# A change to a kernel

A Trainium2 kernel in raw Bass. Each change is traced through the code before it is run; then its result is given, and at the end why.

## The inputs

From the reference program:

~~~python
D_MODEL = 1024
BATCH = 1
SEQ = 1024
DEPTH = 1
DEC_BATCH = 8
DEC_SEQ = 4
PAST_LEN = 4096
PAGE_SIZE = 128
HEAD_DIM = 64
ATT_WIDTH = D_MODEL // 2
N_HEADS_A = ATT_WIDTH // HEAD_DIM
N_IDX_HEADS = 8
D_IDX = 64
IDX_ROPE = 32
ROPE_BASE = 10000.0
TOPK_MAX = 256
Q_BLOCK = 128
NUM_BUCKETS = 32
MAX_DISTANCE = 128
SSM_WIDTH = D_MODEL // 2
SSM_HEAD_DIM = 64
SSM_HEADS = SSM_WIDTH // SSM_HEAD_DIM
SSM_GROUPS = 2
D_STATE = 128
CONV_W = 4
CONV_CH = SSM_WIDTH + 2 * SSM_GROUPS * D_STATE
CHUNK = 128
MIX_WIDTH = ATT_WIDTH + SSM_WIDTH
EPS = 1e-6
SPLIT_WIDTHS = (ATT_WIDTH, ATT_WIDTH, ATT_WIDTH, ATT_WIDTH, N_IDX_HEADS * D_IDX, D_IDX, N_IDX_HEADS, SSM_WIDTH, CONV_CH, SSM_HEADS)
IN_COLS = sum(SPLIT_WIDTHS)
kernel_name = "hymba_dsa_ssd_sandwich_step"
_drawn_inputs = setup_inputs
def setup_inputs(seed: int = 0) -> dict:
    key = jax.random.key(seed)
    ks = jax.random.split(key, 20)
    f32 = jnp.float32
    n_pages = PAST_LEN // PAGE_SIZE
    n_pool = (5 * DEC_BATCH * n_pages + 3) // 4
    def nrm(k, shape, s):
        return jax.random.normal(k, shape, f32) * s
    dt0 = jnp.exp(jax.random.uniform(ks[12], (DEPTH, SSM_HEADS), f32, math.log(1e-3), math.log(1e-1)))
    return {
        "x_prompt": nrm(ks[0], (BATCH, SEQ, D_MODEL), 1.0),
        "x_sample": nrm(ks[1], (DEC_BATCH, DEC_SEQ, D_MODEL), 1.0),
        "cache_k": nrm(ks[2], (DEPTH, n_pool, PAGE_SIZE, N_HEADS_A, HEAD_DIM), 1.0),
        "cache_v": nrm(ks[3], (DEPTH, n_pool, PAGE_SIZE, N_HEADS_A, HEAD_DIM), 1.0),
        "cache_kidx": nrm(ks[4], (DEPTH, n_pool, PAGE_SIZE, D_IDX), 1.0),
        "state_ssm": nrm(ks[5], (DEPTH, DEC_BATCH, SSM_HEADS, SSM_HEAD_DIM, D_STATE), 0.5),
        "state_conv": nrm(ks[6], (DEPTH, DEC_BATCH, CONV_W - 1, CONV_CH), 1.0),
        "page_table": jax.random.permutation(ks[7], n_pool)[:DEC_BATCH * n_pages].reshape(DEC_BATCH, n_pages).astype(jnp.int32),
        "g_pre": 1.0 + nrm(ks[8], (DEPTH, D_MODEL), 0.05),
        "w_in": nrm(ks[9], (DEPTH, D_MODEL, IN_COLS), D_MODEL ** -0.5),
        "conv_w": nrm(ks[10], (DEPTH, CONV_W, CONV_CH), CONV_W ** -0.5),
        "conv_b": nrm(ks[11], (DEPTH, CONV_CH), 0.02),
        "dt_bias": dt0 + jnp.log(-jnp.expm1(-dt0)),
        "a_log": jnp.log(jax.random.uniform(ks[13], (DEPTH, SSM_HEADS), f32, 1.0, 16.0)),
        "d_skip": 1.0 + nrm(ks[14], (DEPTH, SSM_HEADS), 0.1),
        "g_ssm": 1.0 + nrm(ks[15], (DEPTH, SSM_WIDTH), 0.05),
        "w_out": nrm(ks[16], (DEPTH, MIX_WIDTH, D_MODEL), MIX_WIDTH ** -0.5),
        "g_post": 1.0 + nrm(ks[17], (DEPTH, D_MODEL), 0.05),
        "rel_bias": nrm(ks[18], (NUM_BUCKETS, N_HEADS_A), 0.5),
    }
def setup_inputs(seed=0):
    import zlib
    import numpy as np
    out = dict(_drawn_inputs(seed))
    spreads = {}
    factors = {}
    for name, (base, spread) in spreads.items():
        noise = np.random.default_rng([zlib.crc32(name.encode()), seed]).standard_normal(out[name].shape)
        drawn = base * np.exp(spread * noise) if base else spread * noise
        out[name] = __import__('jax').numpy.asarray(drawn.astype(out[name].dtype))
    for name, factor in factors.items():
        out[name] = (out[name] * factor).astype(out[name].dtype)
    return out
~~~

## The kernel

This version passes the check below. Parts that the changes do not touch are left out, as marked.

~~~python
from contextlib import ExitStack
import numpy as np
import concourse.bass as bass
from concourse import mybir
F32 = mybir.dt.float32
F16 = mybir.dt.float16
U32 = mybir.dt.uint32
I32 = mybir.dt.int32
ALU = mybir.AluOpType
ACT = mybir.ActivationFunctionType
X_AXIS = mybir.AxisListType.X
P = 128
D_MODEL = 1024
SEQ = 1024
BD, TD = 8, 4
NS = BD * TD
ROWS = SEQ + NS
NT = SEQ // P
PAST, PAGE = 4096, 128
NPAGE = PAST // PAGE
H, DH = 8, 64
# ... lines 22 to 24 left out
AW = H * DH
# ... lines 26 to 28 left out
KT = D_MODEL // P
# ... lines 30 to 35 left out
NG = 8
# ... lines 37 to 40 left out
def shape_constants():
# ... lines 42 to 74 left out
    for d in range(TD):
        s[f"dist{d}"] = (same & (t[None] - t[:, None] == d)).astype(f)
    r = np.arange(2 * P)
    s["rep"] = (np.arange(NS)[:, None] == (r // H)[None]).astype(f)
    c["small"] = np.concatenate([s[n] for n in SMALL], 1).astype(f)
    rr = np.arange(P)
# ... lines 81 to 87 stand in the diff
def small_at(name):
    at = 0
    for n, w in SMALL.items():
        if n == name:
            return at, at + w
        at += w
def build(nc, i, o):
    offs = [P * (n * (n + 1) // 2) for n in range(NT + 1)]
    proj = o["proj"]
    w_v = i["w_in"][0].rearrange("(k p) n -> p k n", p=P)
    zs = nc.dram_tensor("z_gate", [ROWS, 512], F32, kind="Internal").ap()
# ... lines 99 to 105 stand in the diff
    V = nc.vector
    with ExitStack() as ctx:
        def sb(name, shape, dt=F32):
            return ctx.enter_context(nc.sbuf_tensor(name, shape, dt))
# ... lines 110 to 114 left out
        XB = sb("XB", [P, 9 * 1024])
        R2 = sb("R2", [P, 8192])
        QIT = sb("QIT", [P, 4, SEQ])
        KIT = sb("KIT", [P, ROWS])
        SC = sb("scores", [P, offs[NT]])
        WK = sb("WK", [P, 4096])
        ident = sb("ident_sb", [P, P])
        upto = sb("upto_sb", [P, P])
        after = sb("after_sb", [P, P])
        negdiag = sb("negdiag_sb", [P, P])
        rope = sb("rope_sb", [P, NT + 1, 64])
# ... lines 126 to 132 stand in the diff
        QITS = sb("QITS", [P, BD, 32])
        pidx = sb("pidx", [P, 4], U32)
# ... lines 135 to 148 left out
        qblk = sb("qblk", [P, 4, NS, 2])
        kTs = sb("kTs", [P, 4, NS])
# ... lines 151 to 158 stand in the diff
        drow = sb("drow", [P, 3, H])
        dtf = sb("dtf", [P, NT + 1, H])
        Adt = sb("Adt", [P, NT + 1, H])
        ps = ctx.enter_context(nc.psum_tensor("ps", [P, 8, 512], F32))
# ... lines 163 to 167 left out
        X = [WK[:, 2048 * n:2048 * n + 576].rearrange("p (h d) -> p h d", d=DH) for n in range(2)]
# ... lines 169 to 177 left out
        SS = XB[0:NS, 4096:4096 + KEYS]
        kits = [R2[:, 4096 * n:4096 * n + 4096].rearrange("p (t g) -> p t g", g=P) for n in range(2)]
        srelu = [WK[:, 2048 + 512 * n:2560 + 512 * n] for n in range(2)]
        QITf = QIT[:, :, :].rearrange("p c r -> p (c r)")
# ... lines 182 to 206 left out
        G = [hTf[:, 512 * n:512 * n + 512] for n in range(NG)]
        qT = Wf[:, 0:4096].rearrange("p (c r) -> p c r", c=4)
        kT = [Wf[:, 4096:8192].rearrange("p (c r) -> p c r", c=4), hTf[:, 4096:8192].rearrange("p (c r) -> p c r", c=4)]
        vN = XB[:, 0:4096].rearrange("p (t n) -> p t n", t=NT)
        qnat = XB[:, 4096:8192].rearrange("p (t n) -> p t n", t=NT)
        knat = [XB[:, a + 512 * n:a + 512 * n + 512] for a in (2048, 4096) for n in range(4)]
        gate = XB[:, 4096:8192].rearrange("p (t n) -> p t n", t=NT)
        near = WK[:, 0:2048].rearrange("p (h k) -> p h k", h=H)
        nearrev, flip = R2[:, 0:2048].rearrange("p (h k) -> p h k", h=H), R2[:, 2048:2176]
        aout = [WK[:, 3072 + 512 * n:3584 + 512 * n] for n in range(2)]
        lg, Pr, PT, MB = ([R2[:, 2048 * a + 1024 * n:2048 * a + 1024 * n + 1024] for n in range(2)] for a in range(4))
# ... lines 218 to 223 stand in the diff
        Pback = QITf[:, 2880:3392]
        Pnew = QITf[0:NS, 3392:3648]
# ... lines 226 to 231 stand in the diff
        cw = ropef[:, 32:72].rearrange("p (c w) -> p c w", c=8)
        st2 = ropef[:, 72:162].rearrange("p (s t) -> p s t", s=5)
        EX = ropef[:, 162:354].rearrange("p (a t h) -> p a t h", a=3, h=H)
        EXs = ropef[0:NS, 354:370].rearrange("p (a h) -> p a h", a=2)
        ones = KIT[:, 896:1024]
        acc = [R2[:, 2048 + ROWS * n:2048 + ROWS * (n + 1)] for n in range(2)]
# ... lines 238 to 252 left out
        YG = SC[:, :].rearrange("p (t n) -> p t n", t=NT + 1)
# ... lines 254 to 262 left out
        Xds = QITf[0:NS, 2368:2880]
        CTm = QITf[:, 3392:3904].rearrange("p (g b q) -> p g b q", g=2, b=BD)
        X2s = KIT[0:NS, 0:512]
        AdtX = KIT[0:NS, 512:1024]
        BNm = WK[0:NS, 2048:4096].rearrange("p (b n) -> p b n", b=BD)
# ... lines 268 to 275 stand in the diff
        s_const = sem("s_const")
        s_x = [sem(f"s_x{t}") for t in range(NT + 1)]
# ... lines 278 to 317 left out
        for_names = ("gn gnc gnst tn vn qkt qke gsl mb lg ex T pt pv "
# ... lines 319 to 325 stand in the diff
        s_pt16 = sem("s_pt16")
# ... lines 327 to 342 left out
        AUNITS = [(n, h) for n in range(NT) for h in range(H)]
# ... lines 344 to 351 stand in the diff
        with nc.Block() as block:
            @block.sync
            def _(sp):
                loads = [(ident, i["ident"]), (upto, i["upto"]), (after, i["after"]), (negdiag, i["negdiag"]),
# ... lines 356 to 363 left out
                for dst, src in loads:
                    dst = dst if isinstance(dst, bass.AP) else dst[tuple(slice(None) for _ in src.shape)]
                    sp.dma_start(dst, src).then_inc(s_const, 16)
                for g in range(2):
                    src = i["page_table"][4 * g:4 * g + 4, :].rearrange("b (n o) -> (b n) o", o=1)
                    sp.dma_start(ptab[:, g:g + 1], src).then_inc(s_const, 16)
                for t in range(NT + 1):
                    src = i["x_prompt"][0, t * P:(t + 1) * P, :] if t < NT else i["x_sample"].rearrange("b t d -> (b t) d")
# ... lines 372 to 383 left out
                for g in range(2):
                    src = wis[g * 16:(g + 1) * 16, :].rearrange("r (h o) -> (r h) o", o=1)
# ... lines 386 to 440 left out
            def _(pool):
                for t in range(NT + 1):
                    pool.wait_ge(s_rope, 5 * (t + 1))
                    dst = o["kidx_prompt"][0, 0, t * P:(t + 1) * P, :] if t < NT else o["kidx_sample"][0].rearrange("b t d -> (b t) d")
# ... lines 445 to 463 left out
            def _(pe):
# ... lines 465 to 514 left out
                for u, (n, h) in enumerate(UNITS):
                    if u >= 4:
                        pe.wait_ge(s_relu, u - 3)
                    pair, L = 2 * (u % 4), (n + 1) * P
# ... lines 519 to 769 left out
            def _(dve):
                V.memset(stat[:, :], 1.0).then_inc(s_ini, 1)
                V.memset(bis[:, :, :], 1.0).then_inc(s_ini, 1)
                for par, (k_rows, q_rows) in enumerate(zip(KITh, QITSh)):
                    rws = slice(DH * (1 - par), DH * (1 - par) + DH)
# ... lines 775 to 809 left out
                V.tensor_copy(SC[:, 0:P], negdiag[:, :]).then_inc(S_["cm"], 1)
                V.memset(SC[:, P:2 * P], 0.0).then_inc(S_["cm"], 1)
                V.tensor_copy(SC[:, 2 * P:3 * P], negdiag[:, :]).then_inc(S_["cm"], 1)
                V.memset(qblk[:, :, :, :], 0.0).then_inc(S_["sqz"], 1)
                for d in range(TD):
                    V.tensor_tensor(relc[:, d, :], relc[:, d, :], relc[:, TD, :], ALU.subtract).then_inc(S_["rc"], 1)
# ... lines 816 to 837 left out
                for u, (n, h) in enumerate(UNITS):
                    L = (n + 1) * P
# ... lines 840 to 856 left out
                for u in range(4):
# ... lines 858 to 863 left out
                    for n in range(4 * u, 4 * u + 4):
                        _, par, tc = SUNITS[n]
                        a = 64 * (u % 2) + 32 * tc + par
                        dst = SS[:, 0:PAST].rearrange("q (g s) -> q s g", g=NPAGE)[:, a:a + 31:2, :]
                        src = ps[0:NS, 6 + n % 2, :].rearrange("q (s g) -> q s g", g=NPAGE)
# ... lines 869 to 888 left out
                with dve.Fori(0, 2) as j:
                    for q in range(16):
# ... lines 891 to 897 left out
                        for k, n in enumerate(BLOCKS):
                            L = (n + 1) * P
# ... lines 900 to 939 left out
                V.tensor_scalar(slot31[:, :], ps[:, 6, 15 * NS:16 * NS], -1.0, None, ALU.add).then_inc(S_["s31"], 1)
# ... lines 941 to 968 left out
                for ct in range(8):
# ... lines 970 to 973 left out
                    if ct < len(BLOCKS):
                        k, n = ct, BLOCKS[ct]
                        L = (n + 1) * P
# ... lines 977 to 995 left out
        S_ = {n: sem("a_" + n) for n in dict.fromkeys(for_names.split()) if n not in FIRST}
        s_G = [sem(f"s_G{n}") for n in range(NG)]
        with nc.Block() as block:
            @block.sync
            def _(sp):
                sp.dma_start(nearrev, bass.AP(gnr.tensor, 0, [[1, P], [384, H], [1, 2 * P]])).then_inc(S_["tn"], 16)
                sp.dma_start(flip, i["flip"]).then_inc(S_["tn"], 16)
                for n, src in enumerate(("dt_bias", "a_log", "d_skip")):
                    sp.dma_start(drow[:, n, :], i[src].to_broadcast([P, H])).then_inc(S_["dr"], 16)
                for dst, src in ((qs_nat, proj[0, SEQ:ROWS, :]), (ks_nat, proj[1, SEQ:ROWS, :]), (vs_nat, proj[2, SEQ:ROWS, :]),
                                 (gs_nat, proj[3, SEQ:ROWS, :])):
                    sp.dma_start(dst, src).then_inc(S_["sq0"], 16)
                sp.wait_ge(S_["qkt"], 8)
                sp.dma_start(vN, proj[2, 0:SEQ, :].rearrange("(t p) n -> p t n", p=P)).then_inc(S_["vn"], 16)
# ... lines 1010 to 1016 stand in the diff
                        sp.wait_ge(S_["kq"], 2 * (q - 1))
                    sp.dma_start(qbc[q % 2], proj[0, SEQ + q:SEQ + q + 1, :].to_broadcast([P, AW])).then_inc(S_[f"qb{q % 2}"], 16)
                    if q % H == 4 and q > H:
                        block_io(done)
                        done += 1
                for n in range(done, NT):
# ... lines 1023 to 1028 stand in the diff
                for n in range(NT):
                    if n >= 2:
# ... lines 1031 to 1033 left out
                sp.dma_start(zt[0][0:NS, :], zs[SEQ:ROWS, :]).then_inc(S_["z0"], 16)
                sp.wait_ge(S_["kq"], 128)
# ... lines 1036 to 1043 left out
                sp.dma_start(zt[1], i["g_ssm"].to_broadcast([P, 512])).then_inc(S_["gsl2"], 16)
                sp.dma_start(gpost, i["g_post"].to_broadcast([P, D_MODEL])).then_inc(S_["gpl"], 16)
                sp.wait_ge(S_["hfo"], 16)
                ys = o["y_sample"].rearrange("b t d -> (b t) d")
                def load_x(t):
                    src = i["x_prompt"][0, t * P:(t + 1) * P, :] if t < NT else i["x_sample"].rearrange("b t d -> (b t) d")
# ... lines 1050 to 1056 stand in the diff
                    sp.wait_ge(S_["ofb"], t + 1)
                    sp.dma_start(o["y_prompt"][0, t * P:(t + 1) * P, :], fin[t % 2]).then_inc(S_[f"oo{t % 2}"], 16)
# ... lines 1059 to 1061 left out
                sp.dma_start(ys, fin[0][0:NS, :]).then_inc(S_["oo0"], 16)
# ... lines 1063 to 1066 left out
            def _(pool):
# ... lines 1068 to 1076 left out
                for u, (n, h) in enumerate(AUNITS):
                    L, par = (n + 1) * P, u % 2
# ... lines 1079 to 1101 left out
            def _(pe):
# ... lines 1103 to 1120 left out
                for c in range(4):
                    dst = ps[0:NS, 5, 0:2 * P].rearrange("k (q h) -> k q h", h=H)[:, :, 2 * c:2 * c + 2]
# ... lines 1123 to 1138 left out
                pe.wait_ge(S_["exd"], 2)
                pe.wait_ge(S_["avs"], 1)
                pe.wait_ge(S_["sm"], 3)
                def att_qk(u):
                    n, h = AUNITS[u]
                    L = (n + 1) * P
                    if u >= 2:
                        pe.wait_ge(S_["lg"], 2 * (u - 1))
                    for c in range(0, L, 512):
                        w = min(512, L - c)
                        ins = pe.matmul(ps[:, 2 * (u % 2) + c // 512, 0:w], qT[:, h // 2, n * P:(n + 1) * P],
                                        kT[h % 2][:, h // 2, c:c + w], start=True, stop=True)
# ... lines 1151 to 1173 stand in the diff
                    for half in range(2):
                        col = (half * NS + q) * H
# ... lines 1176 to 1192 stand in the diff
                    elif step == AT_LOGITS:
                        pe.wait_ge(S_["LsT"], 1)
                        for grp in range(2):
                            for half in range(2):
                                ins = pe.transpose(ps[:, 7, grp * 256 + half * P:grp * 256 + half * P + P],
# ... lines 1198 to 1205 left out
                    elif step == AT_BACKNEW:
                        pe.wait_ge(S_["PBe"], 1)
                        for grp in range(2):
                            ins = pe.transpose(ps[0:NS, 7, grp * P:(grp + 1) * P], SMx[:, grp, 256:288], ident[:, :])
# ... lines 1210 to 1218 stand in the diff
                pe.wait_ge(S_["tne"], 2)
                for step in range(NA + 3):
                    if step < NA:
                        att_qk(step)
                    if 2 <= step <= NA + 1:
                        att_T(step - 2)
                    if step >= 3:
                        att_pv(step - 3)
# ... lines 1227 to 1232 stand in the diff
                        pe.wait_ge(S_[f"cl{n}"], 16)
                    if n:
                        pe.wait_ge(S_["xTe"], 2 * n)
                    for c in range(4):
                        pe.transpose(ps[:, 6, c * P:(c + 1) * P], cv[:, c, c0:c0 + P], ident[:, :])
# ... lines 1238 to 1320 left out
                for c in range(4):
                    ins = pe.transpose(ps[:, 6, c * NS:(c + 1) * NS], YG[0:NS, NT, c * P:(c + 1) * P], ident[0:NS, 0:NS])
                ins.then_inc(S_["mts"], 1)
                pe.wait_ge(S_["mte"], 1)
# ... lines 1325 to 1351 stand in the diff
            @block.scalar
            def _(act):
                act.wait_ge(S_["tnm"], 1)
                for a in range(2):
                    nc.scalar.copy(near[:, 4 * a:4 * a + 4, :].rearrange("p h k -> p (h k)"),
                                   ps[:, 2 * a:2 * a + 2, :].rearrange("p a k -> p (a k)")).then_inc(S_["tne"], 1)
                for m in range(8):
                    act.wait_ge(S_["qkt"], m + 1)
                    for par in range(2):
                        rws = slice(DH * par, DH * par + DH)
                        nc.scalar.copy(kT[par][rws, :, m * P:(m + 1) * P],
                                       ps[rws, 4 + 2 * (m % 2), :].rearrange("p (c r) -> p c r", c=4)).then_inc(S_["qke"], 1)
# ... lines 1364 to 1372 left out
                nc.scalar.copy(kTs[:, :, :], ps[:, 7, 4 * NS:8 * NS].rearrange("p (c q) -> p c q", c=4)).then_inc(S_["sqe"], 1)
                nc.scalar.activation(gTs[:, :, :], ps[:, 7, 8 * NS:12 * NS].rearrange("p (c q) -> p c q", c=4), ACT.Silu).then_inc(S_["avs"], 1)
                act.wait_ge(S_["exm"], 1)
                nc.scalar.activation(EX.rearrange("p a t h -> p (a t h)"), ps[:, 6, 0:192], ACT.Exp).then_inc(S_["exd"], 1)
                nc.scalar.activation(EXs.rearrange("p a h -> p (a h)"), ps[0:NS, 6, 192:192 + 2 * H], ACT.Exp).then_inc(S_["exd"], 1)
                def soft(u):
                    n, h = AUNITS[u]
                    L = (n + 1) * P
# ... lines 1381 to 1393 stand in the diff
                        act.wait_ge(S_["smx"], 2)
                        for grp in range(2):
                            nc.scalar.activation(SMx[:, grp, :], SMx[:, grp, :], ACT.Exp, bias=smst[:, 1, grp:grp + 1],
                                                 accum_out=smst[:, 2, grp:grp + 1]).then_inc(S_["sme"], 1)
                    elif step == AT_BACK:
                        act.wait_ge(S_["PB"], 1)
                        nc.scalar.copy(Pback, ps[:, 7, :]).then_inc(S_["PBe"], 1)
# ... lines 1401 to 1406 stand in the diff
                for n in range(NT):
# ... lines 1408 to 1412 left out
                    nc.scalar.copy(xN[n % 2], ps[:, 6, :]).then_inc(S_["xTe"], 1)
                    nc.scalar.copy(BN[n % 2], ps[:, 2, 256:512]).then_inc(S_["xTe"], 1)
# ... lines 1415 to 1426 left out
                nc.scalar.copy(xNs, ps[0:NS, 6, :]).then_inc(S_["sc2"], 1)
                nc.scalar.copy(BNs, ps[0:NS, 2, 256:512]).then_inc(S_["sc2"], 1)
                nc.scalar.activation(segEs.rearrange("p h l -> p (h l)"), ps[0:NS, 1, 0:H * NS], ACT.Exp).then_inc(S_["sc2"], 1)
                nc.scalar.activation(cdP[:, :, :].rearrange("p j b -> p (j b)"), ps[:, 1, 256:256 + 4 * BD], ACT.Exp).then_inc(S_["cde"], 1)
                act.wait_ge(S_["stz"], 1)
                for n in range(NT + 1):
                    m = rows(n)
                    act.wait_ge(S_["yg"], n + 1)
                    nc.scalar.activation(segE[n % 2].rearrange("p h l -> p (h l)")[0:m, 0:512], YG[0:m, n, :], ACT.Square,
                                         accum_out=st2[0:m, 0, n:n + 1]).then_inc(S_["sq2"], 1)
                    act.wait_ge(S_["sq2"], n + 1)
                act.wait_ge(S_["rt2"], 2)
# ... lines 1439 to 1454 stand in the diff
                    nc.scalar.activation(fin[t % 2][0:m, :], ps[0:m, pair:pair + 2, :].rearrange("p a b -> p (a b)"), ACT.Square,
                                         accum_out=st2[0:m, 0, NT + 1 + t:NT + 2 + t]).then_inc(S_["osq"], 1)
# ... lines 1457 to 1459 left out
            def _(dve):
                hb = [P, NT + 1, H]
                for par in range(2):
                    V.memset(kT[par][DH * (1 - par):DH * (1 - par) + DH], 0.0).then_inc(S_["kz"], 1)
                V.memset(st2, 1.0).then_inc(S_["stz"], 1)
# ... lines 1465 to 1481 left out
                for d in range(TD):
                    dst = nb3 if d == 0 else nt3
# ... lines 1484 to 1494 left out
                for grp in range(2):
                    V.tensor_tensor(SMx[:, grp, 256:288], ps[:, 5, 256 + NS * grp:256 + NS * grp + NS], msk[:, grp, 0:NS], ALU.add).then_inc(S_["sm"], 1)
                def key_logits(q):
                    dve.wait_ge(S_[f"qb{q % 2}"], 16 * (q // 2 + 1))
                    if q:
                        dve.wait_ge(S_["Lr"], 2 * q)
                    for half in range(2):
                        n = 2 * q + half
                        dve.wait_ge(s_G[n % NG], 16 * (n // NG + 1))
                        V.tensor_tensor(prod[half], G[n % NG], qbc[q % 2], ALU.mult).then_inc(S_["kq"], 1)
                    for half in range(2):
# ... lines 1506 to 1516 stand in the diff
                                dve.wait_ge(S_["sm"], 5)
                            V.tensor_scalar(fmask, iota[:, :], msk[:, grp, NS:NS + 1], NEG, ALU.is_ge, ALU.mult).then_inc(S_["sm"], 1)
                            dve.wait_ge(S_["sm"], 4 + 2 * grp)
                            dve.wait_ge(S_["LT"], 1)
                            V.tensor_tensor(SMx[:, grp, 0:256], ps[:, 7, 256 * grp:256 * grp + 256], fmask, ALU.add).then_inc(S_["sm"], 1)
                        dve.wait_ge(S_["sm"], 7)
                        V.tensor_reduce(smst[:, 0, :], SMx, X_AXIS, ALU.max).then_inc(S_["smx"], 1)
                        dve.wait_ge(S_["smx"], 1)
                        V.tensor_scalar(smst[:, 1, :], smst[:, 0, :], -1.0, None, ALU.mult).then_inc(S_["smx"], 1)
                    elif step == AT_NORM:
                        dve.wait_ge(S_["sme"], 2)
                        V.reciprocal(smst[:, 3, :], smst[:, 2, :]).then_inc(S_["smr"], 1)
                        dve.wait_ge(S_["smr"], 1)
                        for grp in range(2):
# ... lines 1531 to 1545 stand in the diff
                        n, h = AUNITS[u]
                        L = (n + 1) * P
                        dve.wait_ge(S_["qk"], u + 1)
                        dve.wait_ge(S_["mb"], u + 1)
                        if u >= 2:
                            dve.wait_ge(S_["ex"], u - 1)
                        src = ps[:, 2 * (u % 2):2 * (u % 2) + 2, :].rearrange("p a b -> p (a b)")[:, 0:L]
# ... lines 1553 to 1556 left out
                        if u < NS:
                            q = u
# ... lines 1559 to 1574 stand in the diff
                        key_logits(step)
                    sample_part(step)
                def bc(v, m, w):
                    return v.rearrange("p (h o) -> p h o", o=1).to_broadcast([m, H, w])
                def hd(v):
                    return v.rearrange("p (h d) -> p h d", h=H)
                def seg_rhs(n):
                    if n:
                        dve.wait_ge(S_["seg"], n)
# ... lines 1584 to 1595 stand in the diff
                        seg_rhs(n + 1)
                    dve.wait_ge(S_["xTe"], 2 * n + 2)
                    if n >= 2:
                        dve.wait_ge(S_["st"], n - 1)
                    V.tensor_tensor(CBm[par], ps[:, 2, 0:256].rearrange("p (g l) -> p g l", g=2), upto[:, None, :].to_broadcast([P, 2, P]), ALU.mult).then_inc(S_["CBe"], 1)
# ... lines 1601 to 1688 left out
                for n in range(NT + 1):
                    m = rows(n)
                    V.scalar_tensor_tensor(YG[0:m, n, :], YG[0:m, n, :], st2[0:m, 4, n:n + 1], zt[1][0:m, :], ALU.mult, ALU.mult).then_inc(S_["gs2"], 1)
                def mix_evac(t):
# ... lines 1693 to 1699 stand in the diff
                    m, pair = rows(t), 2 + 2 * (t % 3)
                    if t + 1 < NT:
                        mix_evac(t + 1)
# ... lines 1703 to 1708 left out
                    V.tensor_tensor(fin[t % 2][0:m, :], fin[t % 2][0:m, :], xres[t % 4][0:m, :], ALU.add).then_inc(S_["ofb"], 1)
# ... lines 1710 to 1723 left out
    ins = {n[3:]: nc.dram_tensor(n, a.shape, mybir.dt.from_np(a.dtype), kind="ExternalInput").ap() for n, a in arrays.items()}
# ... lines 1725 to 1733 left out
~~~

## The check

Each version is built for the chip and then run in the instruction-level simulator with its race detector on. The run must end, and the outputs must be finite and agree with the reference within bounds. A version can fail by a data race, a semaphore race, a deadlock, NaN or inf, wrong values, a read of memory that it has not written, or a refusal by the build. The simulator fills memory that was never written with NaN and refuses most reads of bytes that still belong to an earlier tile.

## Change 1, to the kernel above

~~~diff
--- before.py
+++ after.py
@@ -81,7 +81,7 @@
     rb, rt = rr // 32, rr % 32 // H
     c["wselmask"] = np.stack([((4 * g + rb)[:, None] == b[None]) & (rt[:, None] == t[None]) for g in range(2)], 1).astype(f).reshape(P, 64)
     c["iota"] = np.tile(np.arange(256, dtype=f)[None], (P, 1))
-    c["iotap"] = np.concatenate([k[:, None], k[:, None] // 16 == np.arange(8)[None]], 1).astype(f)
+    c["iotap"] = np.concatenate([k[:, None], k[:, None] // 16 == np.arange(8)[None], k[:, None] % H == np.arange(H)[None]], 1).astype(f)
     return c
 SMALL = {"upto_s": NS, "after_s": NS, "all_s": NS, "newcausal": TD, "negother": NS, "bsel": BD,
          "dist0": NS, "dist1": NS, "dist2": NS, "dist3": NS, "rep": 2 * P}
@@ -99,7 +99,7 @@
     xbcs = nc.dram_tensor("xbc_t", [CONV_CH, ROWS], F32, kind="Internal").ap()
     slots = nc.dram_tensor("slot_rows", [NS, TOPK], U32, kind="Internal").ap()
     gnr = nc.dram_tensor("near_bias", [H, 384], F32, kind="Internal").ap()
-    atts = nc.dram_tensor("gated_attention", [SEQ, AW], F32, kind="Internal").ap()
+    atts = nc.dram_tensor("gated_attention_t", [AW, SEQ], F32, kind="Internal").ap().rearrange("(c p) r -> p c r", p=P)
     ckrows = i["cache_k"][0].rearrange("n s h d -> (n s) (h d)")
     cvrows = i["cache_v"][0].rearrange("n s h d -> (n s) (h d)")
     wis = nc.dram_tensor("wi_sample", [NS, H], F32, kind="Internal").ap()
@@ -126,7 +126,7 @@
         small = sb("small_sb", [NS, sum(SMALL.values())])
         wselmask = sb("wselmask_sb", [P, 2, NS])
         iota = sb("iota_sb", [P, 256])
-        iotap = sb("iotap_sb", [P, 9])
+        iotap = sb("iotap_sb", [P, 9 + H])
         stat = sb("stat", [P, 64])
         WI = sb("WI", [P, NT + 1, H])
         KD = sb("KD", [P, 2, 2, DH])
@@ -151,8 +151,7 @@
         gTs = sb("gTs", [P, 4, NS])
         mixTs = sb("mix_ts", [P, 8, NS])
         relc = sb("relc", [NS, TD + 1, H])
-        rs = sb("rs", [P, 2, H])
-        rr = sb("rr", [P, H])
+        rs = sb("rs", [P, 2, 2])
         nmx = sb("nmx", [P, 2, 2])
         smst = sb("smst", [P, 8, 2])
         msk = sb("msk", [P, 2, NS + 1])
@@ -218,6 +217,9 @@
         qbc = [QITf[:, 512 * n:512 * n + 512] for n in range(2)]
         prod = [XB[:, 8192 + 512 * n:8704 + 512 * n] for n in range(2)]
         OHn = [QITf[:, 1024 + 256 * n:1280 + 256 * n] for n in range(2)]
+        strip = [XB[:, 8192 + 248 * n:8440 + 248 * n] for n in range(4)]
+        own = QITf[:, 1536:2048]
+        own2 = QITf[:, 2048:2304].rearrange("p (g c d) -> p g c d", g=2, c=2)
         Lsb = QITf[:, 1536:2048]
         Lnew = QITf[0:NS, 2048:2304]
         SMx = QITf[:, 2304:2880].rearrange("p (g s) -> p g s", g=2)
@@ -226,6 +228,7 @@
         nbias = QITf[0:NS, 3648:3904]
         nb2 = QITf[0:NS, 3904:4096]
         fmask = KIT[:, 0:256]
+        gateT = KIT[:, 256:768]
         qs_nat, ks_nat, vs_nat, gs_nat = (KIT[0:NS, 256:768], *(WK[0:NS, 2048 + 512 * n:2560 + 512 * n] for n in range(3)))
         ropef = rope[:, :, :].rearrange("p t c -> p (t c)")
         cdP = ropef[:, 0:32].rearrange("p (j b) -> p j b", j=4)
@@ -268,8 +271,9 @@
         yts = QITf[0:NS, 2880:3392]
         hfin = ST
         wo = hTf[:, 0:8192].rearrange("p (k n) -> p k n", k=KT)
-        mixT, fin = ([R2[:, 2048 * a + 1024 * n:2048 * a + 1024 * n + 1024] for n in range(2)] for a in (2, 3))
-        attn = XB[:, 0:4096].rearrange("p (t n) -> p t n", t=NT)
+        ssmT = [R2[:, 4096 + 512 * n:4608 + 512 * n] for n in range(2)]
+        fin = [R2[:, 6144 + 1024 * n:7168 + 1024 * n] for n in range(2)]
+        attT = XB[:, 0:4096].rearrange("p (c r) -> p c r", c=4)
         xres = [XB[:, 4096 + 1024 * n:5120 + 1024 * n] for n in range(4)]
         gpost = QITf[:, 0:1024]
         before = nc.snapshot_sems()
@@ -319,7 +323,7 @@
                      "attr ao ao_st0 ao_st1 qk far sq0 sqT sqe sqz oh31 kq lnew lne nbi Ls LsT LT sm smx sme smr smn PB PBe "
                      "ctm cl0 cl1 cl2 dr ed dt1 adt exm seg segx sgr xT xTe CBe M Xd Y yo z0 z1 dsk yg stt "
                      "hl hT hTe sy1 sy2 sg1 sg2 sc1 sc2 sc3 fst fin_ hfo cdp cde nsp nse nso gs2 sq2 rt2 nw2 gsl2 wol mxl0 mxl1 xrl0 xrl1 xrl2 xrl3 mT mTA mTB op osq ort oo0 oo1 gpl mts mte os ofa ofb st "
-                     "stz kz tne tnm gl exd qb0 qb1 LTn Lr avs rc s31 cm")
+                     "stz kz nz rc2 pta zz zc ov o2 oT tne tnm gl exd qb0 qb1 LTn Lr avs rc s31 cm")
         FIRST = "gn gnc gnst sqz rc cdp cm s31 cwl cwT cwe scl sce cc cvA tl tle tlo qn kn0 kn1 pqkt pqke".split()
         S_ = {n: sem("a_" + n) for n in FIRST}
         s_pt = sem("s_pt")
@@ -344,8 +348,29 @@
         NA = len(AUNITS)
         PFILLS = [0]
         for n, h in AUNITS:
-            PFILLS.append(PFILLS[-1] + (n + 4) // 4)
+            PFILLS.append(PFILLS[-1] + (n + 4) // 4 + (h == 2))
         AT_LOGITS, AT_MAX, AT_NORM, AT_BACK, AT_BACKNEW, AT_NEW = NS, NS + 2, NS + 3, NS + 4, NS + 5, NS + 6
+        ACT_BLOCKS = 4
+        def evac_wait(engine, fills):
+            by_act = PFILLS[H * ACT_BLOCKS]
+            if fills <= by_act:
+                engine.wait_ge(S_["pta"], fills)
+            else:
+                engine.wait_ge(S_["pt"], fills - by_act)
+        def prob_evac(engine, copy, done, v):
+            n, h = AUNITS[v]
+            if v >= 2:
+                engine.wait_ge(S_["pv"], v - 1)
+            for f in range(PFILLS[v + 1] - PFILLS[v]):
+                w = min(4, n + 1 - 4 * f) * P
+                bank = 4 + 2 * ((PFILLS[v] + f) % 2)
+                engine.wait_ge(S_["T"], PFILLS[v] + f + 1)
+                if 4 * f > n:
+                    if n:
+                        engine.wait_ge(S_["ao"], n)
+                    copy(gateT, ps[:, bank, :]).then_inc(done, 1)
+                else:
+                    copy(PT[v % 2][:, 512 * f:512 * f + w], ps[:, bank, 0:w]).then_inc(done, 1)
         XBANKS = ((0, 1, 2), (3, 4, 7))
         XCOLS = ((0, 512), (512, 512), (SEQ, NS))
         SUNITS = [(u, par, tc) for u in range(4) for par in range(2) for tc in range(2)]
@@ -1010,7 +1035,7 @@
                 sp.dma_start(gate, proj[3, 0:SEQ, :].rearrange("(t p) n -> p t n", p=P)).then_inc(S_["gl"], 16)
                 def block_io(n):
                     sp.wait_ge(S_["ao"], n + 1)
-                    sp.dma_start(atts[n * P:(n + 1) * P, :], aout[n % 2]).then_inc(S_[f"ao_st{n % 2}"], 16)
+                    sp.dma_start(atts[:, :, n * P:(n + 1) * P], aout[n % 2].rearrange("p (c q) -> p c q", c=4)).then_inc(S_[f"ao_st{n % 2}"], 16)
                 done = 0
                 for q in range(NS):
                     if q >= 2:
@@ -1023,6 +1048,8 @@
                     block_io(n)
                 cv_rows = xbcs.rearrange("(c p) r -> p c r", p=P)
                 for n, (dst, a, b) in enumerate(((cv[:, :, 0:P], 0, P), (cv[:, :, P:SEQ], P, SEQ), (cvs, SEQ, ROWS))):
+                    if n == 2:
+                        sp.wait_ge(S_["kq"], 4 * NS)
                     sp.dma_start(dst, cv_rows[:, :, a:b]).then_inc(S_[f"cl{n}"], 16)
                 for b in range(BD):
                     sp.dma_start(H0N[:, b], i["state_ssm"][0, b].rearrange("h p n -> (h p) n").rearrange("(j p) n -> p j n", p=P)).then_inc(S_["hl"], 16)
@@ -1050,7 +1077,7 @@
                     sp.dma_start(xres[t % 4][0:rows(t), :], src).then_inc(S_[f"xrl{t % 4}"], 16)
                 sp.wait_ge(S_["sy1"], 1)
                 for half in range(2):
-                    sp.dma_start(attn[:, 4 * half:4 * half + 4, :], atts[512 * half:512 * half + 512, :].rearrange("(t p) n -> p t n", p=P)).then_inc(S_[f"mxl{half}"], 16)
+                    sp.dma_start(attT[:, :, 512 * half:512 * half + 512], atts[:, :, 512 * half:512 * half + 512]).then_inc(S_[f"mxl{half}"], 16)
                 for t in range(4):
                     load_x(t)
                 for t in range(NT):
@@ -1151,23 +1178,27 @@
                     ins.then_inc(S_["qk"], 1)
                 def att_T(u):
                     n, h = AUNITS[u]
-                    pe.wait_ge(S_["ex"], u + 1)
-                    for f in range((n + 4) // 4):
+                    pe.wait_ge(S_["nz"], u + 1)
+                    for f in range(PFILLS[u + 1] - PFILLS[u]):
                         fill = PFILLS[u] + f
                         if fill >= 2:
-                            pe.wait_ge(S_["pt"], fill - 1)
+                            evac_wait(pe, fill - 1)
                         bank = 4 + 2 * (fill % 2)
+                        if 4 * f > n:
+                            pe.wait_ge(S_["gsl"], 1)
+                            for c in range(4):
+                                ins = pe.transpose(ps[:, bank, c * P:(c + 1) * P], gate[:, n, c * P:(c + 1) * P], ident[:, :])
                         for k in range(4 * f, min(4 * f + 4, n + 1)):
                             ins = pe.transpose(ps[:, bank, (k % 4) * P:(k % 4 + 1) * P], Pr[u % 2][:, k * P:(k + 1) * P], ident[:, :])
                         ins.then_inc(S_["T"], 1)
                 def att_pv(u):
                     n, h = AUNITS[u]
-                    pe.wait_ge(S_["pt"], PFILLS[u + 1])
+                    evac_wait(pe, PFILLS[u] + (n + 4) // 4)
                     if h == 0 and n:
-                        pe.wait_ge(S_["attr"], 2 * n)
+                        pe.wait_ge(S_["ao"], n)
                     for k in range(n + 1):
-                        ins = pe.matmul(ps[:, 5, DH * h:DH * h + DH], PT[u % 2][:, k * P:(k + 1) * P], vN[:, k, DH * h:DH * h + DH],
-                                        start=(k == 0), stop=(k == n))
+                        ins = pe.matmul(ps[DH * (h % 2):DH * (h % 2) + DH, 5, P * (h // 2):P * (h // 2) + P], vN[:, k, DH * h:DH * h + DH],
+                                        PT[u % 2][:, k * P:(k + 1) * P], start=(k == 0), stop=(k == n))
                     ins.then_inc(S_["pv"], 1)
                 def page_bias(q):
                     pe.wait_ge(S_["oh31"], q + 1)
@@ -1176,17 +1207,20 @@
                         ins = pe.matmul(ps[:, 7, col:col + H], OHn[q % 2][:, half * P:(half + 1) * P], pbias[:, H * (q % TD):H * (q % TD) + H],
                                         start=True, stop=True)
                     ins.then_inc(S_["Ls"], 1)
+                def new_values(grp):
+                    if grp:
+                        pe.wait_ge(S_["ov"], 1)
+                    pe.matmul(ps[:, 7, :], Pnew[:, grp * P:(grp + 1) * P], vs_nat, start=True, stop=False, skip_group_check=True)
                 def values(q):
+                    if q == NS // 2:
+                        new_values(1)
+                    at = 120 - H * (q % (NS // 2))
+                    pe.wait_ge(S_["zc"], 2 * q + 2)
                     for half in range(2):
                         n = 2 * NS + 2 * q + half
                         pe.wait_ge(s_G[n % NG], 16 * (n // NG + 1))
-                    for c in range(4):
-                        dst = ps[:, 7, (c * NS + q) * 2:(c * NS + q) * 2 + 2]
-                        for half in range(2):
-                            ins = pe.matmul(dst, G[(2 * NS + 2 * q + half) % NG][:, c * P:(c + 1) * P],
-                                            Pback[:, half * 256 + q * H + 2 * c:half * 256 + q * H + 2 * c + 2],
-                                            start=False, stop=(half == 1), skip_group_check=True)
-                    ins.then_inc(S_["kq"], 2)
+                        ins = pe.matmul(ps[:, 7, :], strip[n % 4][:, at:at + P], G[n % NG], start=False, stop=(half == 1), skip_group_check=True)
+                        ins.then_inc(S_["kq"], 1)
                 def sample_part(step):
                     if step < NS:
                         page_bias(step)
@@ -1210,9 +1244,7 @@
                         ins.then_inc(S_["PB"], 1)
                     elif step == AT_NEW:
                         pe.wait_ge(S_["PBe"], 2)
-                        for c in range(4):
-                            pe.matmul(ps[:, 7, 2 * c * NS:2 * (c + 1) * NS], vs_nat[:, c * P:(c + 1) * P],
-                                      Pnew.rearrange("k (q h) -> k q h", h=H)[:, :, 2 * c:2 * c + 2], start=(c == 0), stop=False, skip_group_check=True)
+                        new_values(0)
                     elif step > AT_NEW:
                         values(step - AT_NEW - 1)
                 pe.wait_ge(S_["vn"], 16)
@@ -1227,6 +1259,10 @@
                     sample_part(step)
                 for q in range(NA + 3 - AT_NEW - 1, NS):
                     values(q)
+                pe.wait_ge(S_["o2"], 4)
+                for grp in range(2):
+                    ins = pe.transpose(ps[:, 7, grp * P:(grp + 1) * P], own2[:, grp].rearrange("p c d -> p (c d)"), ident[:, :])
+                ins.then_inc(S_["oT"], 1)
                 def chunk_a(n):
                     c0 = n * P
                     if n < 2:
@@ -1325,27 +1361,27 @@
                 pe.wait_ge(S_["wol"], 16)
                 pe.wait_ge(S_["nse"], 4 * BD)
                 pe.wait_ge(S_["sy2"], 1)
-                def mix_T(t):
-                    pe.wait_ge(S_[f"mxl{t // 4}"], 16)
-                    if t:
-                        pe.wait_ge(S_["mTA"], t)
-                        pe.wait_ge(S_["mTB"], t)
-                    for k in range(KT):
-                        src = attn[:, t, k * P:(k + 1) * P] if k < 4 else YG[:, t, (k - 4) * P:(k - 3) * P]
-                        ins = pe.transpose(ps[:, k // 4, (k % 4) * P:(k % 4 + 1) * P], src, ident[:, :])
+                def ssm_transposes(t):
+                    if t >= 2:
+                        pe.wait_ge(S_["mTB"], t - 1)
+                    for k in range(4):
+                        ins = pe.transpose(ps[:, t % 2, k * P:(k + 1) * P], YG[:, t, k * P:(k + 1) * P], ident[:, :])
                     ins.then_inc(S_["mT"], 1)
-                mix_T(0)
+                ssm_transposes(0)
                 for t in range(NT + 1):
                     m, pair = rows(t), 2 + 2 * (t % 3)
                     if t + 1 < NT:
-                        mix_T(t + 1)
+                        ssm_transposes(t + 1)
                     if t < NT:
-                        pe.wait_ge(S_["mTA"], t + 1)
                         pe.wait_ge(S_["mTB"], t + 1)
+                        pe.wait_ge(S_[f"mxl{t // 4}"], 16)
                     if t >= 3:
                         pe.wait_ge(S_["ofa"], t - 2)
                     for k in range(KT):
-                        lhsT = mixT[t % 2][:, k * P:(k + 1) * P] if t < NT else mixTs[:, k, :]
+                        if t == NT:
+                            lhsT = mixTs[:, k, :]
+                        else:
+                            lhsT = attT[:, k, t * P:(t + 1) * P] if k < 4 else ssmT[t % 2][:, (k - 4) * P:(k - 3) * P]
                         for a in range(2):
                             ins = pe.matmul(ps[0:m, pair + a, :], lhsT, wo[:, k, 512 * a:512 * a + 512], start=(k == 0), stop=(k == KT - 1))
                     ins.then_inc(S_["op"], 1)
@@ -1381,13 +1417,27 @@
                     act.wait_ge(S_["lg"], 2 * u + 2)
                     if u >= 2:
                         act.wait_ge(S_["T"], PFILLS[u - 1])
-                    if h == 0 and n >= 2:
-                        act.wait_ge(S_["attr"], 2 * (n - 1))
                     nc.scalar.activation(Pr[u % 2][:, 0:L], lg[u % 2][:, 0:L], ACT.Exp, bias=nmx[:, u % 2, 1:2],
-                                         accum_out=rs[:, n % 2, h:h + 1]).then_inc(S_["ex"], 1)
+                                         accum_out=rs[:, u % 2, 0:1]).then_inc(S_["ex"], 1)
+                def fill_strips(q):
+                    if q == 0:
+                        act.wait_ge(S_["zz"], 1)
+                        act.wait_ge(S_["PBe"], 1)
+                    if q >= 2:
+                        act.wait_ge(S_["kq"], 2 * NS + 2 * (q - 1))
+                    for half in range(2):
+                        nc.scalar.copy(strip[(2 * q + half) % 4][:, 120:128], Pback[:, half * 256 + q * H:half * 256 + q * H + H]).then_inc(S_["zc"], 1)
+                def normalise(u):
+                    L = (AUNITS[u][0] + 1) * P
+                    act.wait_ge(S_["rc2"], u + 1)
+                    nc.scalar.mul(Pr[u % 2][:, 0:L], Pr[u % 2][:, 0:L], rs[:, u % 2, 1:2]).then_inc(S_["nz"], 1)
                 for step in range(NA):
                     soft(step)
-                    if step == H - 1:
+                    if step:
+                        normalise(step - 1)
+                    if step >= 2 and AUNITS[step - 2][0] < ACT_BLOCKS:
+                        prob_evac(act, nc.scalar.copy, S_["pta"], step - 2)
+                    if step == 2:
                         act.wait_ge(S_["gl"], 16)
                         nc.scalar.activation(gate, gate, ACT.Silu).then_inc(S_["gsl"], 1)
                     if step == AT_MAX:
@@ -1401,6 +1451,11 @@
                     elif step == AT_BACKNEW:
                         act.wait_ge(S_["PB"], 2)
                         nc.scalar.copy(Pnew, ps[0:NS, 7, 0:256]).then_inc(S_["PBe"], 1)
+                    if step >= AT_NEW:
+                        fill_strips(step - AT_NEW)
+                normalise(NA - 1)
+                for q in range(NA - AT_NEW, NS):
+                    fill_strips(q)
                 def carried_evac(b):
                     act.wait_ge(S_["hT"], b + 1)
                     nc.scalar.copy(H0T[:, b, :], ps[:, 7, :]).then_inc(S_["hTe"], 1)
@@ -1439,16 +1494,8 @@
                 nc.scalar.activation(st2[:, 3, 0:NT + 1], st2[:, 2, 0:NT + 1], ACT.Sqrt).then_inc(S_["rt2"], 1)
                 act.wait_ge(S_["mts"], 1)
                 nc.scalar.copy(mixTs[:, 4:8, :], ps[:, 6, 0:4 * NS].rearrange("p (c q) -> p c q", c=4)).then_inc(S_["mte"], 1)
-                def mix_evac(t):
-                    act.wait_ge(S_["mT"], t + 1)
-                    if t >= 2:
-                        act.wait_ge(S_["op"], t - 1)
-                    nc.scalar.copy(mixT[t % 2][:, 0:512], ps[:, 0, :]).then_inc(S_["mTA"], 1)
-                mix_evac(0)
                 for t in range(NT + 1):
                     m, pair = rows(t), 2 + 2 * (t % 3)
-                    if t + 1 < NT:
-                        mix_evac(t + 1)
                     act.wait_ge(S_["op"], t + 1)
                     if t >= 2:
                         act.wait_ge(S_[f"oo{t % 2}"], 16 * (t // 2))
@@ -1506,11 +1553,23 @@
                         dve.wait_ge(S_["kq"], 2 * q + half + 1)
                         col = (half * NS + q) * H
                         V.tensor_reduce(Lsb[:, col:col + H], prod[half].rearrange("p (h d) -> p h d", h=H), X_AXIS, ALU.add).then_inc(S_["Lr"], 1)
+                def own_columns(grp):
+                    dve.wait_ge(S_["kq"], 2 * NS + NS * (grp + 1))
+                    if grp:
+                        dve.wait_ge(S_["o2"], 2)
+                    V.tensor_tensor(own.rearrange("p (h d) -> p h d", h=H), ps[:, 7, :].rearrange("p (h d) -> p h d", h=H),
+                                    iotap[:, 9:9 + H].rearrange("p (h o) -> p h o", o=1).to_broadcast([P, H, DH]), ALU.mult).then_inc(S_["ov"], 1)
+                    dve.wait_ge(S_["ov"], grp + 1)
+                    for c in range(2):
+                        V.tensor_reduce(own2[:, grp, c, :], own.rearrange("p (h d) -> p d h", h=H), X_AXIS, ALU.add).then_inc(S_["o2"], 1)
                 def sample_part(step):
+                    if step == AT_NEW + 1 + NS // 2:
+                        own_columns(0)
                     if step == AT_LOGITS:
                         dve.wait_ge(S_["Lr"], 2 * NS)
                         dve.wait_ge(S_["Ls"], NS)
                         V.scalar_tensor_tensor(Lsb, Lsb, float(DH) ** -0.5, ps[:, 7, :], ALU.mult, ALU.add).then_inc(S_["LsT"], 1)
+                        V.memset(XB[:, 8192:8192 + 4 * 248], 0.0).then_inc(S_["zz"], 1)
                     elif step == AT_MAX:
                         for grp in range(2):
                             if grp:
@@ -1531,15 +1590,13 @@
                             V.tensor_scalar(SMx[:, grp, :], SMx[:, grp, :], smst[:, 3, grp:grp + 1], None, ALU.mult).then_inc(S_["smn"], 1)
                 def finish_block(n):
                     dve.wait_ge(S_["pv"], 8 * (n + 1))
-                    V.reciprocal(rr[:, :], rs[:, n % 2, :]).then_inc(S_["attr"], 1)
-                    dve.wait_ge(S_["attr"], 2 * n + 1)
+                    evac_wait(dve, PFILLS[H * n + 3])
                     if n >= 2:
                         dve.wait_ge(S_[f"ao_st{n % 2}"], 16 * (n // 2))
-                    V.tensor_tensor(aout[n % 2].rearrange("p (h d) -> p h d", h=H), ps[:, 5, :].rearrange("p (h d) -> p h d", h=H),
-                                    rr[:, :].rearrange("p (h o) -> p h o", o=1).to_broadcast([P, H, DH]), ALU.mult).then_inc(S_["attr"], 1)
-                    dve.wait_ge(S_["attr"], 2 * n + 2)
-                    dve.wait_ge(S_["gsl"], 1)
-                    V.tensor_tensor(aout[n % 2], aout[n % 2], gate[:, n, :], ALU.mult).then_inc(S_["ao"], 1)
+                    V.tensor_tensor(aout[n % 2], ps[:, 5, :], gateT, ALU.mult).then_inc(S_["ao"], 1)
+                def invert_sum(u):
+                    dve.wait_ge(S_["ex"], u + 1)
+                    V.reciprocal(rs[:, u % 2, 1:2], rs[:, u % 2, 0:1]).then_inc(S_["rc2"], 1)
                 for step in range(NA + 3):
                     u = step
                     if u < NA:
@@ -1559,16 +1616,10 @@
                             if q >= 2:
                                 dve.wait_ge(S_["Ls"], q - 1)
                             V.tensor_scalar(OHn[q % 2], iota[:, :], slot31[:, q:q + 1], None, ALU.is_equal).then_inc(S_["oh31"], 1)
-                    if 2 <= step <= NA + 1:
-                        v = step - 2
-                        n, h = AUNITS[v]
-                        if v >= 2:
-                            dve.wait_ge(S_["pv"], v - 1)
-                        for f in range((n + 4) // 4):
-                            w = min(4, n + 1 - 4 * f) * P
-                            dve.wait_ge(S_["T"], PFILLS[v] + f + 1)
-                            bank = 4 + 2 * ((PFILLS[v] + f) % 2)
-                            V.tensor_copy(PT[v % 2][:, 512 * f:512 * f + w], ps[:, bank, 0:w]).then_inc(S_["pt"], 1)
+                    if 1 <= step <= NA:
+                        invert_sum(step - 1)
+                    if 2 <= step <= NA + 1 and AUNITS[step - 2][0] >= ACT_BLOCKS:
+                        prob_evac(dve, V.tensor_copy, S_["pt"], step - 2)
                     if step >= 3 and AUNITS[step - 3][1] == H - 1:
                         finish_block(AUNITS[step - 3][0])
                     if step < NS:
@@ -1584,12 +1635,14 @@
                     V.tensor_tensor(segR, bc(Adt[:, n, :], P, P), upto[:, None, :].to_broadcast([P, H, P]), ALU.mult).then_inc(S_["sgr"], 1)
                 dve.wait_ge(S_["adt"], 2)
                 dve.wait_ge(S_["exd"], 2)
+                own_columns(1)
                 seg_rhs(0)
-                dve.wait_ge(S_["kq"], 128)
+                dve.wait_ge(S_["avs"], 1)
+                dve.wait_ge(S_["oT"], 1)
                 for b in range(2):
-                    r = 64 * b
-                    src = ps[r:r + 64, 7, 0:8 * NS].rearrange("p (c q b) -> p c q b", c=4, b=2)[:, :, :, b]
-                    V.tensor_tensor(mixTs[r:r + 64, 0:4, :], src, gTs[r:r + 64, :, :], ALU.mult).then_inc(S_["avs"], 1)
+                    rws = slice(64 * b, 64 * b + 64)
+                    src = ps[rws, 7, 0:256].rearrange("p (q c b) -> p c q b", c=4, b=2)[:, :, :, b]
+                    V.tensor_tensor(mixTs[rws, 0:4, :], src, gTs[rws, :, :], ALU.mult).then_inc(S_["avs"], 1)
                 for n in range(NT):
                     par = n % 2
                     if n + 1 < NT:
@@ -1693,7 +1746,7 @@
                     dve.wait_ge(S_["mT"], t + 1)
                     if t >= 2:
                         dve.wait_ge(S_["op"], t - 1)
-                    V.tensor_copy(mixT[t % 2][:, 512:1024], ps[:, 1, :]).then_inc(S_["mTB"], 1)
+                    V.tensor_copy(ssmT[t % 2], ps[:, t % 2, :]).then_inc(S_["mTB"], 1)
                 mix_evac(0)
                 dve.wait_ge(S_["gpl"], 16)
                 for t in range(NT + 1):
~~~

### Trace

1. The diff, in order.
- `iotap` grows from 9 to 17 columns; the last eight are `k % H == h`.
- `atts` becomes [AW, SEQ], viewed as `p c r`.
- `rs` becomes [P, 2, 2] and `rr` goes.
- New views: `strip` (XB 8192..9184), `own` (QITf 1536:2048), `own2` (QITf 2048:2304), `gateT` (KIT 256:768), `ssmT`, `attT`.
- New semaphores: nz, rc2, pta, zz, zc, ov, o2, oT.
- `PFILLS` gains one fill at h == 2. `evac_wait` and `prob_evac` split PT evacuation between ACT (blocks 0 to 3) and DVE (4 to 7).
- SP stores transposed blocks, waits `kq` before `cvs`, and loads `attT`.
- PE: `att_T` waits nz and transposes the gate; `att_pv` writes a transposed result to bank 5; `values` accumulates in bank 7; the tail uses `ssm_transposes`.
- ACT: `normalise`, `fill_strips`, earlier Silu, and no `mix_evac`.
- DVE: `own_columns`, `invert_sum`, a new `finish_block`, and a new `mixTs` source.

2. Probability chain. `soft(u)` writes `rs[:, u % 2, 0:1]` and increments ex. `invert_sum(u)` waits ex u+1, and `normalise(u)` waits rc2 u+1 and increments nz. Can `soft(2)` overwrite slot 0 early? It waits `T >= PFILLS[1]`; that transpose waited nz 1, which followed rc2 1. `invert_sum(2)` writes column 1 after ex 3, and `soft(2)` itself stood behind T and so behind nz 1. Slots and `Pr` reuse are ordered at every u.

3. Circular wait? At step s, ACT runs soft(s), normalise(s-1), then evacuates s-2. DVE at step s makes the logits for s and then `invert_sum(s-1)`. PE at step s runs att_qk(s), att_T(s-2) needing nz s-1 (ACT step s-1), and att_pv(s-3) needing an evacuation from ACT step s-1 or DVE step s-1. Each edge points to an earlier place. At the end, `normalise(NA - 1)` needs DVE step 64, which exists since the DVE loop runs to NA+2.

4. Fill counts. For n=0, PFILLS is 0,1,2,4,...; unit 2 has fills 2 and 3. In fill 3, f=1 and 4>0, so the gate branch runs and the `k` range is empty. For n=3, `(3+4)//4`=1, so f=1 is the gate; for n=4, f=0,1 are P and f=2 is the gate (8>4). `att_pv` waits `PFILLS[u] + (n + 4) // 4`, which leaves out the gate fill rightly.
At u=32, `by_act = PFILLS[32]`. Fill by_act waits `pta >= by_act - 1`, the next waits all of pta, then pt 1. Each semaphore has one incrementing engine, and banks 4 and 6 are rewritten only after their evacuation.

5. Gate. Silu now stands at step 2, and `att_T(2)` at PE step 4 waits gsl 1. `gl` comes from SP after qkt 8, before any `block_io`. `gateT` aliases `qs_nat`; PE's sample transposes precede the loop in PE order and ACT waits T for the gate fill. For block n>0 the copy waits `ao >= n`: finish_block(n-1) is at DVE step 8n+2, the gate evacuation at 8n+4. `finish_block(n)` waits `evac_wait(dve, PFILLS[H * n + 3])`, which includes that fill.

6. Bank 5 values. lhsT is vN [128 keys, 64], rhs is PT [128 keys, 128 queries], output partitions 64*(h%2), columns 128*(h//2). The Trainium skill takes the column tile from the output's start partition, at 0/32/64/96, so 64 is legal. Each start clears bits of the bank on those quadrants, not data, and each head's group ends before the next begins. Row h%2*64+d in chunk c is feature 128c+64(h%2)+d = 64h+d, matching gateT and `atts`. `att_pv` at h=0 waits `ao >= n`, so the bank is read out first.

7. Sample values. `strip[n % 4]` is 248 wide with Pback in columns 120:128; the window starts at 120-8(q%16). At q=0 it is 120:248, putting heads at rows 0..7; at q=15 it is 0:128, putting them at rows 120..127. PE n=64+2q+half gives the same slot modulo 4 as ACT's 2q+half. The zeroing covers 992=4*248 columns after `Lr >= 2*NS`, so all `prod` reads are done; ACT waits zz. Reuse: `fill_strips(q)` waits kq 64+2(q-1), which is values(q-2) complete.

8. Does kq still end at 128? 64 from DVE, then 1 per half for 32 queries: 128. The PE part begins after LsT, behind every DVE increment. The finer increment serves G slots in the same count order; the Pool's wait is in a left-out line.

9. Second half. `new_values(1)` waits ov 1; `own_columns(0)` waits kq 96, met by values(15) at PE step AT_NEW+16, and DVE stands at AT_NEW+17. No cycle. `vs_nat` is WK 2560:3072, clear of `aout` at 3072:4096; Pnew keeps QITf 3392:3648. The leftovers also match: ACT fills q=26..31, PE runs values 28..31, and fill(26) needs values(24), issued at PE step 63.

10. Diagonal pick. Row p has head p%8, the mask keeps that head's 64 columns, and the reduce over h gives [P, 64] twice. The transpose gives rows c*64+d and columns grp*128+8(q%16)+h. The read `(q c b)` viewed as `p c q b` has h=2c+b, matching mixTs [64, 4, 32]. PE waits o2 4 before overwriting bank 7, and DVE waits oT before reading. Lsb and Lnew are dead by then through LT and sm. Can `seg_rhs(0)`, issued before the oT wait, write over own2? `segR` is defined in a left-out line, so this stays open without a printed overlap.

11. SP. `cvs` now waits kq 128, guarding the strips if it lies at XB 8192. PE, ACT and Pool need nothing that SP issues later to reach 128, so no hang shows.

12. Tail. `ssm_transposes(t)` uses bank t%2 and waits mTB t-1 from t=2. `mix_evac(t)` reuses ssmT after op t-1, which covers t-2. PE waits mTB t+1 and the mxl half holding rows t*128. attT chunk k matches wo rows 128k. The ACT evacuation went together with every mTA wait that is printed.

13. Build rules. Each new DVE operation has one PSUM input at most; matmul widths are at most 512; SBUF barely changes. Eight more semaphores are allocated; the total depends on left-out lines, against the skill's 256.

14. The riskiest new access is the rewriting of strips under PE's matmuls, closed by `act.wait_ge(S_["kq"], 2 * NS + 2 * (q - 1))`. Unseen aliases of own2 are the remaining doubt. The forecast is a pass.

Verdict before the run: it passes the check (chance of passing: 77 in 100).

### Result

The version passed the check.

## Why change 1 passed

A near version failed with a semaphore race:

~~~text
SemaphoreRace: DVE (I-8272) increments semaphore 109:a_pt from 36 to 37 and is not ordered after PE (I-5413)'s wait for it >= 36, which can be met by Activation (I-7139) (incremented it to 36) and also by this update: on hardware the wait may pass after either.
~~~

From that version to this one:

~~~diff
--- before.py
+++ after.py
@@ -324,5 +324,5 @@
                      "ctm cl0 cl1 cl2 dr ed dt1 adt exm seg segx sgr xT xTe CBe M Xd Y yo z0 z1 dsk yg stt "
                      "hl hT hTe sy1 sy2 sg1 sg2 sc1 sc2 sc3 fst fin_ hfo cdp cde nsp nse nso gs2 sq2 rt2 nw2 gsl2 wol mxl0 mxl1 xrl0 xrl1 xrl2 xrl3 mT mTA mTB op osq ort oo0 oo1 gpl mts mte os ofa ofb st "
-                     "stz kz nz rc2 zz zc ov o2 oT tne tnm gl exd qb0 qb1 LTn Lr avs rc s31 cm")
+                     "stz kz nz rc2 pta zz zc ov o2 oT tne tnm gl exd qb0 qb1 LTn Lr avs rc s31 cm")
         FIRST = "gn gnc gnst sqz rc cdp cm s31 cwl cwT cwe scl sce cc cvA tl tle tlo qn kn0 kn1 pqkt pqke".split()
         S_ = {n: sem("a_" + n) for n in FIRST}
@@ -352,5 +352,11 @@
         AT_LOGITS, AT_MAX, AT_NORM, AT_BACK, AT_BACKNEW, AT_NEW = NS, NS + 2, NS + 3, NS + 4, NS + 5, NS + 6
         ACT_BLOCKS = 4
-        def prob_evac(engine, copy, v):
+        def evac_wait(engine, fills):
+            by_act = PFILLS[H * ACT_BLOCKS]
+            if fills <= by_act:
+                engine.wait_ge(S_["pta"], fills)
+            else:
+                engine.wait_ge(S_["pt"], fills - by_act)
+        def prob_evac(engine, copy, done, v):
             n, h = AUNITS[v]
             if v >= 2:
@@ -363,7 +369,7 @@
                     if n:
                         engine.wait_ge(S_["ao"], n)
-                    copy(gateT, ps[:, bank, :]).then_inc(S_["pt"], 1)
+                    copy(gateT, ps[:, bank, :]).then_inc(done, 1)
                 else:
-                    copy(PT[v % 2][:, 512 * f:512 * f + w], ps[:, bank, 0:w]).then_inc(S_["pt"], 1)
+                    copy(PT[v % 2][:, 512 * f:512 * f + w], ps[:, bank, 0:w]).then_inc(done, 1)
         XBANKS = ((0, 1, 2), (3, 4, 7))
         XCOLS = ((0, 512), (512, 512), (SEQ, NS))
@@ -1177,5 +1183,5 @@
                         fill = PFILLS[u] + f
                         if fill >= 2:
-                            pe.wait_ge(S_["pt"], fill - 1)
+                            evac_wait(pe, fill - 1)
                         bank = 4 + 2 * (fill % 2)
                         if 4 * f > n:
@@ -1188,5 +1194,5 @@
                 def att_pv(u):
                     n, h = AUNITS[u]
-                    pe.wait_ge(S_["pt"], PFILLS[u] + (n + 4) // 4)
+                    evac_wait(pe, PFILLS[u] + (n + 4) // 4)
                     if h == 0 and n:
                         pe.wait_ge(S_["ao"], n)
@@ -1431,5 +1437,5 @@
                         normalise(step - 1)
                     if step >= 2 and AUNITS[step - 2][0] < ACT_BLOCKS:
-                        prob_evac(act, nc.scalar.copy, step - 2)
+                        prob_evac(act, nc.scalar.copy, S_["pta"], step - 2)
                     if step == 2:
                         act.wait_ge(S_["gl"], 16)
@@ -1585,5 +1591,5 @@
                 def finish_block(n):
                     dve.wait_ge(S_["pv"], 8 * (n + 1))
-                    dve.wait_ge(S_["pt"], PFILLS[H * n + 3])
+                    evac_wait(dve, PFILLS[H * n + 3])
                     if n >= 2:
                         dve.wait_ge(S_[f"ao_st{n % 2}"], 16 * (n // 2))
@@ -1614,5 +1620,5 @@
                         invert_sum(step - 1)
                     if 2 <= step <= NA + 1 and AUNITS[step - 2][0] >= ACT_BLOCKS:
-                        prob_evac(dve, V.tensor_copy, step - 2)
+                        prob_evac(dve, V.tensor_copy, S_["pt"], step - 2)
                     if step >= 3 and AUNITS[step - 3][1] == H - 1:
                         finish_block(AUNITS[step - 3][0])
~~~

The place most likely to break was the split of the `PT` evacuation: ACT copies blocks 0 to 3 and DVE blocks 4 to 7. Blocks 0 to 3 hold 4 × (8 + 1) = 36 fills, so `by_act` is 36. `evac_wait` sends counts up to 36 to `pta`, which only ACT increments, and later ones to `pt` less 36, which only DVE increments.

The near version used one `pt` for both. Its message names that seam: ACT makes it 36, DVE 37, and PE's wait for 36 can be met by either. The wait is likely that of fill 37 in `att_T(32)` or that of `att_pv(31)`; both ask for 36. Once the T increment of fill 36 lands, no printed wait orders DVE's first copy after ACT's last; the message itself says that DVE's increment is not ordered after PE's wait. If DVE's came first, a count of 36 would stand with ACT's copy of unit 31 still pending, so `att_pv(31)` could read `PT` too early (not run).

The deciding rule comes from the message: a counted wait must not be reachable by another engine's increment that is ordered neither after the wait nor after the increments it counts. Before the change DVE alone incremented `pt`. The other risks close too: the strips by the `kq` wait in `fill_strips`, bank 5 and `gateT` by `ao`.

On a chip. No chip run of this version is shown, and a pass in the simulator leaves that open.

The trace in hindsight. The forecast was right. Step 4 decided it: "Each semaphore has one incrementing engine" is what separates this version from the near one, and its boundary counts recompute: fill 36 waits `pta` 35, fill 37 waits `pta` 36, fill 38 waits `pt` 1. Steps 8 (the Pool's wait), 10 (`segR`), 11 (where `cvs` lies) and 13 (the semaphore total) leaned on left-out lines. The pass settles, for the simulator and the build, that `seg_rhs(0)` does not disturb `own2` unordered and that the semaphores fit.

To carry over. When a change hands part of one engine's counted increments to a second engine, check at the handover count whether the second engine's increment can meet a wait meant for the first; here separate semaphores and a rebased count keep them apart.
